# A change to a kernel

A Trainium2 kernel in Tile for eight cores. Each change is traced through the code before it is run; then its result is given, and at the end why.

## The inputs

From the reference program:

~~~python
D_MODEL = 1024
BATCH = 1
SEQ = 512
DEPTH = 2
RMS_EPS = 1e-6
NEG_INF = -1e30
Q_BLOCK = 128
GLA_HEADS = 4
GLA_DK = 64
GLA_DV = 128
GLA_GATE_RANK = 16
GLA_TAU = 16.0
GLA_CHUNK = 64
DSA_HEADS = 4
DSA_HEAD_DIM = 64
IDX_HEADS = 8
IDX_DIM = 32
DSA_TOPK = 256
MLA_HEADS = 4
MLA_Q_RANK = 192
MLA_KV_RANK = 128
MLA_NOPE_DIM = 64
MLA_ROPE_DIM = 32
MLA_V_DIM = 64
MLA_QK_DIM = MLA_NOPE_DIM + MLA_ROPE_DIM
ROPE_THETA = 10000.0
D_FF = 4 * D_MODEL
GLA_WIDTH = GLA_HEADS * GLA_DV
DSA_WIDTH = DSA_HEADS * DSA_HEAD_DIM
MLA_WIDTH = MLA_HEADS * MLA_V_DIM
D_MIX = GLA_WIDTH + DSA_WIDTH + MLA_WIDTH
IN_SPLITS = (
    GLA_HEADS * GLA_DK,
    GLA_HEADS * GLA_DK,
    GLA_WIDTH,
    GLA_WIDTH,
    GLA_GATE_RANK,
    DSA_WIDTH,
    DSA_WIDTH,
    DSA_WIDTH,
    IDX_HEADS * IDX_DIM,
    IDX_DIM,
    IDX_HEADS,
    MLA_Q_RANK,
    MLA_KV_RANK,
    MLA_ROPE_DIM,
)
D_IN = sum(IN_SPLITS)
kernel_name = "hybrid_gla_dsa_mla_parallel_heads"
~~~

The reference program's inputs, by name, type and shape, before any split over the cores:

~~~text
x: bfloat16 [1, 512, 1024]
attn_norm: bfloat16 [2, 1024]
w_in: bfloat16 [2, 1024, 2968]
gla_gate_up: bfloat16 [2, 16, 256]
gla_gate_bias: bfloat16 [2, 256]
gla_out_norm: bfloat16 [2, 4, 128]
dsa_q_norm: bfloat16 [2, 64]
dsa_k_norm: bfloat16 [2, 64]
dsa_out_norm: bfloat16 [2, 4, 64]
mla_q_latent_norm: bfloat16 [2, 192]
mla_kv_latent_norm: bfloat16 [2, 128]
mla_w_uq: bfloat16 [2, 192, 384]
mla_w_ukv: bfloat16 [2, 128, 512]
mla_q_norm: bfloat16 [2, 96]
mla_k_norm: bfloat16 [2, 96]
mla_out_norm: bfloat16 [2, 4, 64]
w_out: bfloat16 [2, 1024, 1024]
mlp_norm: bfloat16 [2, 1024]
w_up: bfloat16 [2, 1024, 4096]
w_down: bfloat16 [2, 4096, 1024]
~~~

## The kernel

This version passes the check below. Parts that the changes do not touch are left out, as marked.

~~~python
import numpy as np
import concourse.bass as bass
from concourse import mybir
ACT = mybir.ActivationFunctionType
ALU = mybir.AluOpType
AX = mybir.AxisListType
F32 = mybir.dt.float32
BF16 = mybir.dt.bfloat16
GROUPS = [list(range(8))]
NEG = -1e30
RING = 7
EPS = 1e-6
def input_shard_spec():
    return {"x": (None, ("core_a", "core_b", "hbm"), None)}
def _const_table():
    c = np.zeros((128, 712), np.float32)
    c[:, 0:128] = np.eye(128)
    i = np.arange(128)
    same = (i[:, None] // 64) == (i[None, :] // 64)
    a, b = i[:, None] % 64, i[None, :] % 64
    c[:, 128:256] = a == b
    c[:, 256:384] = (same & (a <= b)) / 16.0
# ... lines 23 to 48 left out
def kernel(tc, ins, outs):
    nc = tc.nc
    out = outs[0]
    V, S, P, T = nc.vector, nc.scalar, nc.gpsimd, nc.tensor
    ctab = nc.inline_tensor(_const_table(), name="ctab")
    rtab = nc.inline_tensor(_rank_table(), name="rtab")
    A_, B_ = slice(0, 64), slice(64, 128)
# ... lines 56 to 60 left out
    ):
        S.preload_act_table_set("natural_log_exp_and_others")
        def ps(name):
            return pp.tile([128, 512], F32, name=name, tag="ps")
        SHARED = {"sgm", "xg", "rl", "a32", "Lm", "Ld", "rr", "qw0", "qw1", "sqm", "sqd", "EE"}
        ALIAS = {"tmx": "az", "qdh": "pTs", "qmh": "pTs", "XA": "R2", "HA": "R1", "Z": "R1", "aT0": "R2", "aT0_": "pTs", "aT1_": "pTs", "src": "R3", "src0": "R2", "src1": "R3", "OT_hi": "hT_hi", "OT_lo": "hT_lo", "xo0": "iqs", "wt": "ke", "tsw": "la", "xo1": "qkg", "stt": "iqs", "mr": "acc", "st": "qkg", "gx": "qkd", "junk2": "junk"}
        def sb(shape, name, dt=F32, bufs=1):
            if name in SHARED:
                return sp.tile(shape, dt, name=name, tag="t2k", bufs=5)
            return sp.tile(shape, dt, name=name, tag=ALIAS.get(name, name), bufs=bufs)
        pid = nc.sync.partition_id()
        Xb = sb([128, 512], "Xb", BF16)
        xv = ins["x"][0].rearrange("q (h c) -> h q c", h=2)
        nc.sync.dma_start(out=Xb[A_, :], in_=xv[0])
        nc.sync.dma_start(out=Xb[B_, :], in_=xv[1])
        CT = cp.tile([128, 584], F32, name="CT")
        nc.scalar.dma_start(out=CT[:, 0:256], in_=ctab[:, 0:256])
        ident = CT[:, 0:128]
# ... lines 79 to 87 left out
        RT = cp.tile([128, 904], F32, name="RT")
        cm_idx = RT[:, 0:256]
        cmask = RT[:, 256:768]
# ... lines 91 to 94 left out
        identb = cp.tile([128, 128], BF16, name="identb")
        glT = cp.tile([17, 64], F32, name="glT")
        P.memset(glT[:], 1.0)
        def row(name, l, a=None, b=None):
            ap = ins[name][l:l + 1, :] if len(ins[name].shape) == 2 else ins[name][l:l + 1].rearrange("o a b -> o (a b)")
            return ap if a is None else ap[:, a:b]
        def load_small(l, e1, e2, e3):
            g = {}
            small = wp.tile([128, 1920], BF16, name=f"gains{l}", tag="gains")
            def ld(eng, off, rows, n, src):
                dst = small[rows, off:off + n]
                eng.dma_start(out=dst if src.shape[0] == 1 and len(src.shape) == 2 else dst.rearrange("p (a b) -> p a b", a=src.shape[1]),
                              in_=src.partition_broadcast(64) if len(src.shape) == 2 else src.broadcast_to([64] + list(src.shape[1:])))
                return small[:, off:off + n]
            ld(e1, 0, A_, 512, row("attn_norm", l, 0, 512))
            g["attn"] = ld(e1, 0, B_, 512, row("attn_norm", l, 512, 1024))
            ld(e2, 512, A_, 192, row("mla_q_latent_norm", l))
            ld(e2, 512, B_, 128, row("mla_kv_latent_norm", l))
            g["latfull"] = small[:, 512:704]
            ld(e3, 800, A_, 64, row("dsa_q_norm", l))
            g["dsaqk"] = ld(e3, 800, B_, 64, row("dsa_k_norm", l))
            uq0 = wp.tile([128, 384], BF16, name=f"uq0{l}", tag="uq0")
            e3.dma_start(out=uq0[:], in_=ins["mla_w_uq"][l, 0:128, :])
            uq1 = wp.tile([64, 384], BF16, name=f"uq1{l}", tag="uq1")
            e3.dma_start(out=uq1[:], in_=ins["mla_w_uq"][l, 128:192, :])
            ukv = wp.tile([128, 512], BF16, name=f"ukv{l}", tag="ukv")
            e3.dma_start(out=ukv[:], in_=ins["mla_w_ukv"][l])
            ld(e3, 704, A_, 96, row("mla_q_norm", l))
            g["mlaqk"] = ld(e3, 704, B_, 96, row("mla_k_norm", l))
            gu = wp.tile([17, 256], BF16, name=f"gu{l}", tag="gu")
            e3.dma_start(out=gu[0:16, :], in_=ins["gla_gate_up"][l])
            e3.dma_start(out=gu[16:17, :], in_=row("gla_gate_bias", l))
            g["glao"], g["dsao"], g["mlao"], g["mlp"] = small[:, 864:1120], small[:, 1120:1248], small[:, 1248:1376], small[:, 1376:1888]
            def late(e4):
                for e, rows in enumerate((A_, B_)):
                    ld(e4, 864, rows, 256, eo("gla_out_norm", e))
                    ld(e4, 1120, rows, 128, eo("dsa_out_norm", e))
                    ld(e4, 1248, rows, 128, eo("mla_out_norm", e))
                ld(e4, 1376, A_, 512, row("mlp_norm", l, 0, 512))
                ld(e4, 1376, B_, 512, row("mlp_norm", l, 512, 1024))
            def eo(name, e):
                return ins[name][l:l + 1, e::2, :]
            g["late"] = late
            guf = wp.tile([17, 256], F32, name=f"guf{l}", tag="guf")
            GC = wp.tile([128, 96], F32, name=f"GC{l}", tag="GC")
            GS = wp.tile([128, 32], F32, name=f"GS{l}", tag="GS")
            g.update(gu=gu, guf=guf, uq0=uq0, uq1=uq1, ukv=ukv, GC=GC, GS=GS)
            return g
        def prep_small(g):
            P.tensor_copy(g["guf"][:], g["gu"][:])
            mk = g["mlaqk"]
            P.tensor_copy(g["GC"][:, 0:64], mk[:, 0:64])
            P.tensor_tensor(g["GC"][:, 64:96], mk[:, 64:96], ropeC, ALU.mult)
            P.tensor_tensor(g["GS"][:, 0:16], mk[:, 80:96], ropeS[:, 0:16], ALU.mult)
            P.tensor_tensor(g["GS"][:, 16:32], mk[:, 64:80], ropeS[:, 16:32], ALU.mult)
        W = [None, None]
        WIN = (((2320, 2968), (1536, 1808)), ((1808, 2320), (0, 512)), ((512, 1536),))
        def load_in(l, which, gate=None):
            v = ins["w_in"][l].rearrange("(k p) c -> p k c", p=128)
            for i in which:
                t = wp.tile([128, 8, 1024], BF16, name=f"win{l}_{i}", tag="ring", bufs=RING)
                if gate is not None:
                    P.tensor_copy(t[0:1, :, ::512], gate)
                o = 0
                for a, b in WIN[i]:
                    n = 4 if b - a < 300 else 16 if b - a > 1000 else 8
                    for j in range(n):
                        ks = slice(j * 8 // n, j * 8 // n + max(8 // n, 1))
                        if n == 16:
                            c0 = a + j % 2 * 512
                            nc.sync.dma_start(out=t[:, ks, o + c0 - a:o + c0 - a + 512], in_=v[:, ks, c0:c0 + 512])
                            continue
                        nc.sync.dma_start(out=t[:, ks, o:o + b - a], in_=v[:, ks, a:b])
                    W[l].setdefault("win", []).append((t, a, b, o))
                    o += b - a
                    if l == 0 and a == 2320:
                        nc.sync.dma_start(out=RT[:, 0:256], in_=rtab[bass.ds(pid * 128, 128), 0:256])
                if l == 0 and i == 1:
                    nc.sync.dma_start(out=RT[:, 256:904], in_=rtab[bass.ds(pid * 128, 128), 256:904])
        def load_out(l, part=None, gate=None):
            if part in (None, 0):
                W[l]["wout"] = wp.tile([128, 8, 1024], BF16, name=f"wout{l}", tag="ring", bufs=RING)
            t = W[l]["wout"]
            wo = ins["w_out"][l]
            if gate is not None:
                for p0 in (0, 64):
                    P.tensor_copy(t[p0:p0 + 1, 0 if part is None else 4:8, 0:2], gate[p0:p0 + 1, 0:16 if part is None else 8].rearrange("p (a b) -> p a b", b=2))
            if part in (None, 0):
                for k in range(4):
                    nc.sync.dma_start(out=t[:, k, :], in_=wo[128 * k:128 * k + 128])
            if part in (None, 1):
                for j in range(2):
                    for pr in range(2):
                        r0 = 512 + j * 256 + pr * 128
                        nc.sync.dma_start(out=t[pr * 64:pr * 64 + 64, 4 + 2 * j:6 + 2 * j, :], in_=wo[r0:r0 + 128].rearrange("(e d) c -> d e c", e=2))
        def load_mlp_ts(l, gate):
            for key, src in (("up", ins["w_up"][l].rearrange("(k p) (b c) -> b p k c", p=128, b=4)),
                             ("dn", ins["w_down"][l].rearrange("(b k p) c -> b p k c", p=128, b=4))):
                W[l][key] = []
                for c in range(4):
                    t = wp.tile([128, 8, 1024], BF16, name=f"{key}{l}{c}", tag="ring", bufs=RING)
# ... lines 196 to 206 left out
        def load_mlp_tp(l, gate):
            t = wp.tile([128, 8192], BF16, name=f"mlp{l}", tag="ring", bufs=RING)
            P.tensor_copy(t[0:1, ::512], gate)
            up = t[:, 0:4096].rearrange("p (k c) -> p k c", k=8)
            dn = t[:, 4096:8192].rearrange("p (k c) -> p k c", k=4)
            us = ins["w_up"][l][:, bass.ds(pid * 512, 512)].rearrange("(k p) c -> p k c", p=128)
            ds = ins["w_down"][l][bass.ds(pid * 512, 512), :].rearrange("(k p) c -> p k c", p=128)
            for j in range(4):
                nc.sync.dma_start(out=up[:, 2 * j:2 * j + 2, :], in_=us[:, 2 * j:2 * j + 2, :])
            for j in range(4):
                nc.sync.dma_start(out=dn[:, j, :], in_=ds[:, j, :])
            W[l]["up"], W[l]["dn"] = up, dn
        W[0] = load_small(0, nc.scalar, nc.gpsimd, nc.gpsimd)
        nc.scalar.dma_start(out=CT[:, 256:584], in_=ctab[:, 256:584])
        load_in(0, (0, 1, 2))
        W[0]["late"](nc.sync)
        load_out(0, 0)
        V.tensor_copy(identb[:], ident)
        prep_small(W[0])
        X = Xb
        def rstd(ss, shape, scale, name, power=-0.5):
            t = sb(shape, name + "_l", bufs=1)
            r = sb(shape, name + "_r", bufs=1)
            S.activation(t[:], ss, ACT.Ln, bias=eps[0:shape[0]], scale=scale)
            S.activation(r[:], t[:], ACT.Exp, scale=power)
            return r
        def split(hi, lo, src):
            S.copy(hi, src)
            V.tensor_tensor(lo, src, hi, ALU.subtract)
        def norm_T(X, gain, npass, power):
            dt = F32 if npass == 2 else BF16
            xg = sb([128, 512], "xg", dt)
            V.tensor_tensor(xg[:], X[:], gain, ALU.mult)
            junk = sb([128, 512], "junk", BF16)
            ss = sb([128, 1], "ssx")
            S.activation(junk[:], X[:], ACT.Square, accum_out=ss[:])
            tp = pp.tile([128, 512], dt, name="hTps", tag="ps")
            for j in range(4):
                T.transpose(tp[:, j * 128:(j + 1) * 128], xg[:, j * 128:(j + 1) * 128], ident if npass == 2 else identb[:])
            p = ps("ssps")
            T.matmul(p[:, 0:1], lhsT=fold, rhs=ss[:], start=True, stop=True)
            hi = sb([128, 512], "hT_hi", BF16)
            S.copy(hi[:], tp[:])
            parts = [hi]
            if npass == 2:
                lo = sb([128, 512], "hT_lo", BF16)
                V.tensor_tensor(lo[:], tp[:], hi[:], ALU.subtract)
                parts.append(lo)
            r = rstd(p[:, 0:1], [128, 1], 1.0 / 1024, "rx", power)
            return parts, r
        def gather(cc, i, dst, src):
            inc = cc.remote_dma_broadcast_einops(dst, src, remote_sem=cc.sems[i], repeat="R p f -> S p R f")
            cc.wait_inc(cc.sems[i], inc, acquire=[dst])
        def exchange(cc, i, dst, src):
            inc = cc.remote_dma_broadcast_einops(dst, src, remote_sem=cc.sems[i], rearrange="R p S f -> S p R f")
            cc.wait_inc(cc.sems[i], inc, acquire=[dst])
        def warm(n):
            w = pp.tile([128, 512], F32, name="warm", tag="lg", bufs=2)
            for _ in range(n):
                T.matmul(w[:], lhsT=identb[:], rhs=W[1]["mlp"], start=True, stop=True)
        for l in range(2):
            g = W[l]
            mpass = 2 if l == 0 else 1
            IKA = sb([96, 8, 64], "IKA", BF16)
            R1 = sb([128, 8, 384 * mpass], "R1", BF16)[:]
            R2 = sb([128, 8, 256 * mpass], "R2", BF16)
            R3 = sb([128, 8, 258], "R3") if mpass == 2 else sb([128, 8, 260], "R3", BF16)
            ccm = tc.collective(replica_groups=GROUPS, shared_outs=[IKA[:], R1, R2[:], R3[:]], sems=4)
            cc = ccm.__enter__()
            if l == 0:
                MS = tc.manual_schedule(engines={mybir.EngineType.PE, mybir.EngineType.DVE, mybir.EngineType.Activation, mybir.EngineType.Pool})
                MS.__enter__()
            if l == 1:
                prep_small(g)
                warm(6)
            hh, r = norm_T(X, g["attn"], 2, -0.5)
            if l == 1:
                warm(3)
            kc = [slice(j * 128 + half * 64, j * 128 + half * 64 + 64) for half in range(2) for j in range(4)]
            hT = [[p_[:, c] for c in kc] for p_ in hh]
            def wcols(c0, c1, k):
                for t, a, b, o in g["win"]:
                    if a <= c0 and c1 <= b:
                        return t[:, k, o + c0 - a:o + c1 - a]
            def proj(name, a, b, npass=2, mid=None):
                p = ps(name)
                for t in range(npass):
                    for k in range(8):
                        if mid is not None and (t, k) == ((1, 0) if npass == 2 else (0, 4)):
                            mid()
                        st, sp_ = (t == 0 and k == 0), (t == npass - 1 and k == 7)
                        for rows, f in ((A_, a), (B_, b)):
                            rhs = f(k)
                            n = int(np.prod(rhs.shape[1:]))
                            o = p[rows, 0:n]
                            if len(rhs.shape) == 3:
                                o = o.rearrange("p (x y) -> p x y", x=rhs.shape[1])
                            T.matmul(o, lhsT=hT[t][k], rhs=rhs, start=st, stop=sp_)
                return p
            def cols(a, b):
                return lambda k: wcols(a, b, k)
            def heads(a, b, d, e):
                return lambda k: wcols(a, b, k).rearrange("p (x e d) -> p x e d", e=2, d=d)[:, :, e, :]
            n_ = mpass
# ... lines 311 to 315 left out
            IK = sb([96, 64], "IK", BF16)
            S.copy(IK[:], tk[0:96, 0:64])
            iqs = sb([64, 256], "iqs")
            V.tensor_scalar(iqs[:], psI[A_, 0:256], r[A_], None, ALU.mult)
            V.tensor_tensor(IK[32:64, :], tk[32:64, 0:64], IK[32:64, :], ALU.subtract)
            gather(cc, 0, IKA[:], IK[:])
            if l == 1:
                load_in(1, (2,), IKA[0:1, :, 0:2])
            iw2 = sb([128, 8], "iw2")
            V.tensor_scalar(iw2[A_, :], psI[B_, 32:40], r[B_], None, ALU.mult)
            V.tensor_scalar(iw2[B_, :], psI[B_, 32:40], r[B_], None, ALU.mult)
            tq = ps("tq")
            for h in range(8):
                T.transpose(tq[0:32, h * 64:(h + 1) * 64], iqs[:, h * 32:(h + 1) * 32], ident[A_, A_])
            psM = proj("psM", cols(2616, 2808), cols(2808, 2968), n_)
            psD = proj("psD", cols(1552, 1808), cols(1808, 2064), n_)
            junk2 = sb([128, 384], "junk2", BF16)
            IQ = sb([96, 512], "IQ", BF16)
            S.copy(IQ[0:32, :], tq[0:32, :])
            S.copy(IQ[32:64, :], tq[0:32, :])
            V.tensor_tensor(IQ[64:96, :], tq[0:32, :], IQ[0:32, :], ALU.subtract)
            ssl = sb([128, 1], "ssl")
            S.activation(junk2[A_, 0:192], psM[A_, 0:192], ACT.Square, scale=r[A_], accum_out=ssl[A_])
            S.activation(junk2[B_, 0:128], psM[B_, 0:128], ACT.Square, scale=r[B_], accum_out=ssl[B_])
            psDv = psD[:, 0:256].rearrange("p (h d) -> p h d", h=4)
            qkd = sb([128, 4, 64], "qkd")
            V.tensor_tensor(qkd[:], psDv, g["dsaqk"].unsqueeze(1).broadcast_to([128, 4, 64]), ALU.mult)
            rl_ = rstd(ssl[:], [128, 1], invlat, "rlat")
            sc_st = {"acc": cm_idx}
            def score_mm(hp):
                p = ps("idxs")
                for e in range(2):
                    h = hp * 2 + e
                    for kh in range(2):
                        T.matmul(p[kh * 64:kh * 64 + 64, e * 256:(e + 1) * 256], lhsT=IQ[:, h * 64:(h + 1) * 64],
                                 rhs=IKA[:, kh * 4:kh * 4 + 4, :], start=True, stop=True)
                rl = sb([128, 512], "rl")
                S.activation(rl[:], p[:], ACT.Relu)
                return rl
            def score_acc(hp, rl):
                for e in range(2):
                    h = hp * 2 + e
                    na = sb([128, 256], "acc", bufs=3)
                    V.scalar_tensor_tensor(na[:], rl[:, e * 256:(e + 1) * 256], iw2[:, h:h + 1], sc_st["acc"], ALU.mult, ALU.add)
                    sc_st["acc"] = na[:]
# ... lines 361 to 389 left out
            qdh = sb([128, n_, 4, 64], "qdh", BF16, bufs=2)
# ... lines 391 to 417 left out
            tkst = {"i": 0, "cur": acc}
            def step(n=1):
                for _ in range(n):
                    i = tkst["i"]
                    if i >= 16:
                        return
                    V.max(top[:, i * 8:(i + 1) * 8], tkst["cur"])
                    if i < 15:
                        nx = sb([128, 256], "mr", bufs=3)
                        V.match_replace(nx[:], top[:, i * 8:(i + 1) * 8], tkst["cur"], -3e38)
                        tkst["cur"] = nx[:]
                    tkst["i"] += 1
# ... lines 430 to 445 left out
            KW = 128 * n_
# ... lines 447 to 454 left out
            td = pp.tile([128, 512], BF16, name="td", tag="ps")
# ... lines 456 to 461 left out
            qmh = sb([128, n_, 4, 96], "qmh", BF16, bufs=2)
# ... lines 463 to 468 left out
            az = sb([128, 128], "az")
            S.activation(az[:], psZ[:, 0:128], ACT.Abs)
            S.activation(az[:], az[:], ACT.Exp, scale=-1.0)
            S.activation(az[:], az[:], ACT.Ln, bias=one_col)
            S2 = sb([128, 512], "S2")
            for a in range(2):
                for b in range(2):
                    S.copy(S2[a * 64:a * 64 + 64, b * 256:(b + 1) * 256], acc[b * 64:b * 64 + 64])
            psG = proj("psG", heads(0, 512, 64, 0), heads(0, 512, 64, 1), n_)
            step()
            la = sb([128, 128], "la")
            V.scalar_tensor_tensor(la[:], psZ[:, 0:128], 0.0, az[:], ALU.min, ALU.subtract)
            psB = ps("psB")
            T.matmul(psB[:, 0:128], lhsT=tri, rhs=la[:], start=True, stop=True)
# ... lines 483 to 497 left out
            tm = pp.tile([128, 1024], BF16, name="tm", tag="ps")
            def tm_T():
                for h in range(4):
                    for t in range(n_):
                        c0 = (h * n_ + t) * 128
                        T.transpose(tm[0:96, c0:c0 + 128], qmh[:, t, h, :], identb[:])
            psH = proj("psH", heads(512, 1536, 128, 0), heads(512, 1536, 128, 1), n_, tm_T)
            tmv = tm[0:96, 0:4 * KW].rearrange("p (a b e c) -> p a b e c", a=4, b=n_, e=2)
            S.copy(km, tmv[:, :, :, 1, :])
            gather(cc, 1, R1, pay1[:])
            step(1)
            EE = sb([128, 384], "EE")
            S.activation(EE[:, 256:384], psB[:, 128:256], ACT.Exp)
# ... lines 511 to 517 left out
            ke = sb([128, 128], "ke")
            V.scalar_tensor_tensor(ke[:], psG[:, 128:256], r[:], EE[:, 256:384], ALU.mult, ALU.mult)
            qkg = sb([128, 256], "qkg")
# ... lines 521 to 544 left out
            gx = sb([128, 256], "gx")
# ... lines 546 to 571 left out
            wt = sb([128, 2, 8, 8], "wt")
# ... lines 573 to 581 left out
            wl = sb([128, 2, 8], "wl")
            P.tensor_tensor(wl[:], wt[:, :, :, 0], gneg.unsqueeze(1).broadcast_to([128, 2, 8]), ALU.add)
            def logits(kind, pr):
                lg = pp.tile([128, 512], F32, name="lg" + kind, tag="lg", bufs=2) if kind == "d" else ps("lg")
                for e in range(2):
                    o = lg[e * 64:e * 64 + 64, :]
                    h = pr * 2 + e
                    if kind == "d":
                        q = qd[e * 64:e * 64 + 64, pr]
                        k = [R1[e * 64:e * 64 + 64, :, (pr * n_ + t) * 64: (pr * n_ + t) * 64 + 64] for t in range(n_)]
                    else:
                        q = qm[:, h]
                        k = [R1[0:96, :, KW + (h * n_ + t) * 64: KW + (h * n_ + t) * 64 + 64] for t in range(n_)]
                    T.matmul(o, lhsT=q[:, 0, :], rhs=k[0], start=True, stop=n_ == 1)
                    if n_ == 2:
                        T.matmul(o, lhsT=q[:, 0, :], rhs=k[1], start=False, stop=False)
                        T.matmul(o, lhsT=q[:, 1, :], rhs=k[0], start=False, stop=True)
                return lg
            OTh = sb([128, 512], "OT_hi", BF16)
            OTl = sb([128, 512], "OT_lo", BF16) if n_ == 2 else None
            def out_T(c0, srcs):
                n = len(srcs) * 128
                tp = ps("tO")
                for j, o in enumerate(srcs):
                    T.transpose(tp[:, j * 128:(j + 1) * 128], o, ident)
                S.copy(OTh[:, c0:c0 + n], tp[:, 0:n])
                if n_ == 2:
                    V.tensor_tensor(OTl[:, c0:c0 + n], tp[:, 0:n], OTh[:, c0:c0 + n], ALU.subtract)
            def out_mm(pX, ks, last):
                for i, k in enumerate(ks):
                    for t in range(n_):
                        for hf in range(2):
                            T.matmul(pX[hf * 64:hf * 64 + 64, :], lhsT=(OTh, OTl)[t][:, k * 64:(k + 1) * 64], rhs=g["wout"][:, k, hf * 512:(hf + 1) * 512],
                                     start=False, stop=last and i == len(ks) - 1 and t == n_ - 1)
            class Att:
                pass
            def att_soft(kind, lgs, mask, pr, A):
                scale = 0.125 if kind == "d" else 96 ** -0.5
                if pr == 0:
                    A.mx = sb([128, 2], "mx" + kind)
                    A.mn = sb([128, 2], "mn" + kind)
                    A.sm = sb([128, 2], "sm" + kind)
                    A.pb = []
                L = sb([128, 512], "L" + kind)
                V.tensor_tensor_reduce(L[:], lgs[pr][:], mask, 1.0, -3e38, ALU.add, ALU.max, A.mx[:, pr:pr + 1])
                V.tensor_scalar(A.mn[:, pr:pr + 1], A.mx[:, pr:pr + 1], -scale, None, ALU.mult)
                pb = sb([128, 512], "pb", BF16, bufs=2)
                S.activation(pb[:], L[:], ACT.Exp, bias=A.mn[:, pr:pr + 1], scale=scale, accum_out=A.sm[:, pr:pr + 1])
                A.pb.append(pb)
            def att_T(kind, pr, A, eng):
                b0 = 0 if kind == "d" else 64
                tp = pp.tile([128, 1024], BF16, name="pT", tag="ps")
                for s_ in range(8):
                    T.transpose(tp[b0:b0 + 64, s_ * 128:(s_ + 1) * 128], A.pb[pr][:, s_ * 64:(s_ + 1) * 64], identb[:])
                pT = sb([128, 1024], "pTs", BF16, bufs=2)
                if eng == "h":
                    S.copy(pT[b0:b0 + 64, 0:512], tp[b0:b0 + 64, 0:512])
                    V.tensor_copy(pT[b0:b0 + 64, 512:1024], tp[b0:b0 + 64, 512:1024])
                elif eng == "a":
                    S.copy(pT[b0:b0 + 64], tp[b0:b0 + 64])
                else:
                    V.tensor_copy(pT[b0:b0 + 64], tp[b0:b0 + 64])
                return pT
            def att_pv(kind, pr, pT, po):
                b0 = 0 if kind == "d" else 64
                w = 64 * n_
                for s_ in range(8):
                    for e in range(2):
                        h = pr * 2 + e
                        rv = R2[b0:b0 + 64, s_, :].rearrange("p (a b) -> p a b", a=n_)[:, :, h * 64:(h + 1) * 64]
                        T.matmul(po[e * 64:e * 64 + 64, pr * w:pr * w + w].rearrange("p (a b) -> p a b", a=n_),
                                 lhsT=pT[b0:b0 + 64, s_ * 128 + e * 64: s_ * 128 + e * 64 + 64], rhs=rv, start=s_ == 0, stop=s_ == 7)
            def att_y(kind, A, po):
                if n_ == 2:
                    y = sb([128, 2, 64], "y" + kind)
                    V.tensor_reduce(y[:], po[:, 0:256].rearrange("p (x t d) -> p x d t", x=2, t=2), AX.X, ALU.add)
                    A.y = y[:]
                else:
                    y = sb([128, 2, 64], "y" + kind)
                    V.tensor_tensor(y[:], po[:, 0:128].rearrange("p (x d) -> p x d", x=2), A.ri[:].unsqueeze(2).broadcast_to([128, 2, 64]), ALU.mult)
                    A.y = y[:]
                ss = sb([128, 2], "sa" + kind)
                jk = sb([128, 64], "jk")
                for pr in range(2):
                    sc_ = A.ri[:, pr:pr + 1] if n_ == 2 else 1.0
                    V.scalar_tensor_tensor(jk[:], A.y[:, pr, :], sc_, A.y[:, pr, :], ALU.mult, ALU.mult, accum_out=ss[:, pr:pr + 1])
                if n_ == 2:
                    V.tensor_tensor(ss[:], ss[:], A.ri[:], ALU.mult)
                A.ra = rstd(ss[:], [128, 2], 1.0 / 64, "ra" + kind)
            def att_o(kind, A):
                fo = A.ra
                if n_ == 2:
                    fo = sb([128, 2], "fo" + kind)
                    V.tensor_tensor(fo[:], A.ra[:], A.ri[:], ALU.mult)
                gg = g["dsao"] if kind == "d" else g["mlao"]
                O = sb([128, 128], "O" + kind)
                for pr in range(2):
                    V.scalar_tensor_tensor(O[:, pr * 64:pr * 64 + 64], A.y[:, pr, :], fo[:, pr:pr + 1], gg[:, pr * 64:pr * 64 + 64], ALU.mult, ALU.mult)
                return O
            def att_ri(kind, A):
                A.ri = sb([128, 2], "ri" + kind)
                V.reciprocal(A.ri[:], A.sm[:])
            lgm = [logits("m", pr) for pr in range(2)]
            lgd = [logits("d", pr) for pr in range(2)]
            M = Att()
            step(13 - tkst["i"])
            att_soft("m", lgm, cmask, 0, M)
            step()
            att_soft("m", lgm, cmask, 1, M)
            S.activation(wl[:], wl[:], ACT.Exp)
            step()
            tsw = sb([128, 128], "tsw")
            S.copy(tsw[A_, 0:120], top[B_, 0:120])
            S.copy(tsw[B_, 0:120], top[A_, 0:120])
            step(16)
            qws = []
            for e in range(2):
# ... lines 699 to 705 left out
            po = ps("po")
# ... lines 707 to 709 left out
            V.tensor_copy(tsw[B_, 120:128], top[A_, 120:128])
            tmx = sb([128, 128], "tmx")
            thr = sb([128, 1], "thr")
            V.tensor_tensor(tmx[:], top[:], tsw[:, ::-1], ALU.max)
            V.tensor_reduce(thr[:], tmx[:], AX.X, ALU.min)
            V.tensor_scalar(thr[:], thr[:], -1e29, None, ALU.max)
            SM = S2
            V.tensor_scalar(SM[:], S2[:], thr[:], NEG, ALU.is_lt, ALU.mult)
            att_ri("m", M)
            D = Att()
            att_soft("d", lgd, SM[:], 0, D)
            att_soft("d", lgd, SM[:], 1, D)
            psOi = [ps("psOi") for pr in range(2)]
            for m in range(7):
                for pr in range(2):
                    pa = slice(pr * 64, pr * 64 + 64)
                    for e in range(2):
                        T.matmul(psOi[pr][e * 64:e * 64 + 64, 0:128], lhsT=qws[e][pa, m, :], rhs=R3[pa, m, e * 128:(e + 1) * 128], start=m == 0, stop=m == 6)
            att_y("m", M, po)
            for pr in range(2):
                V.tensor_tensor(og[:, pr, :], psOi[pr][:, 0:128], og[:, pr, :], ALU.add)
            sso = sb([128, 2], "sso")
            for pr in range(2):
                V.tensor_tensor_reduce(junk2[:, 0:128], og[:, pr, :], og[:, pr, :], 1.0, 0.0, ALU.mult, ALU.add, sso[:, pr:pr + 1])
            ro = rstd(sso[:], [128, 2], 1.0 / 128, "ro")
            Om = att_o("m", M)
            pd0 = att_T("d", 0, D, "h")
            pd1 = att_T("d", 1, D, "v")
            out_T(384, [Om[:]])
            for pr in range(2):
                V.scalar_tensor_tensor(og[:, pr, :], og[:, pr, :], ro[:, pr:pr + 1], sg[:, pr * 128:pr * 128 + 128], ALU.mult, ALU.mult)
            att_ri("d", D)
            po = ps("po")
            att_pv("d", 0, pd0, po)
            out_T(0, [og[:, 0, :], og[:, 1, :]])
            att_pv("d", 1, pd1, po)
            pX = ps("pX")
            T.matmul(pX[:], lhsT=identb[:] if X.dtype == BF16 else ident, rhs=X[:], start=True, stop=False)
            out_mm(pX, [6, 7], False)
            att_y("d", D, po)
            out_mm(pX, [0, 1, 2, 3], False)
            Od = att_o("d", D)
            out_T(256, [Od[:]])
            out_mm(pX, [4, 5], True)
            if l == 1:
                HA = sb([128, 8, 512], "HA", BF16)
                ccm = tc.collective(replica_groups=GROUPS, shared_outs=[HA[:]], sems=1)
                cc = ccm.__enter__()
            hh, r2 = norm_T(pX, g["mlp"], mpass, -1.0)
            if l == 1:
                warm(14)
            X2 = sb([128, 512], "X", bufs=2)
            V.tensor_copy(X2[:], pX[:])
            X = X2
# ... lines 764 to 768 left out
            if l == 0:
                hT = [[p_[:, c] for c in kc] for p_ in hh]
                load_in(1, (0, 1))
                aT_ = sb([128, 2, 2048], "aT0", BF16)
                aT = [aT_[:, 0, :], aT_[:, 1, :]]
                dt = F32 if mpass == 2 else BF16
                idn = ident if mpass == 2 else identb[:]
                def up(b):
                    p = ps("pU")
                    for t in range(mpass):
                        for k in range(8):
                            for hf in range(2):
                                T.matmul(p[hf * 64:hf * 64 + 64, :], lhsT=hT[t][k], rhs=g["up"][b][:, k, hf * 512:(hf + 1) * 512],
                                         start=(k == 0 and t == 0), stop=(k == 7 and t == mpass - 1))
                    rr = sb([128, 512], "rr")
                    S.activation(rr[:], p[:], ACT.Relu)
                    a32 = sb([128, 512], "a32", dt)
                    V.tensor_tensor(a32[:], rr[:], rr[:], ALU.mult)
                    return a32
                def up_T(b, a32):
                    tp = pp.tile([128, 512], dt, name="tU", tag="ps")
                    for j in range(4):
                        T.transpose(tp[:, j * 128:(j + 1) * 128], a32[:, j * 128:(j + 1) * 128], idn)
                    hi = aT[0][:, b * 512:(b + 1) * 512]
                    S.copy(hi, tp[:])
                    if mpass == 2:
                        V.tensor_tensor(aT[1][:, b * 512:(b + 1) * 512], tp[:], hi, ALU.subtract)
                def down(b):
                    for hf2 in range(2):
                        for j in range(4):
                            for t in range(mpass):
                                for hf in range(2):
                                    T.matmul(pX[hf * 64:hf * 64 + 64, :], lhsT=aT[t][:, b * 512 + j * 128 + hf2 * 64: b * 512 + j * 128 + hf2 * 64 + 64],
                                             rhs=g["dn"][b][:, hf2 * 4 + j, hf * 512:(hf + 1) * 512],
                                             start=(t == 0 and b == 0 and hf2 == 0 and j == 0), stop=(t == mpass - 1 and b == 3 and hf2 == 1 and j == 3))
# ... lines 804 to 815 left out
                X2 = sb([128, 512], "X", bufs=2)
                V.scalar_tensor_tensor(X2[:], pX[:], r2[:], X[:], ALU.mult, ALU.add)
                X = X2
            else:
                gather(cc, 0, HA[:], hh[0][:])
                ccm.__exit__(None, None, None)
                aTs = [sb([128, 2, 512], f"aT{i}_", BF16, bufs=2) for i in range(2)]
                pus = [ps("pU") for f in range(4)]
                for f in range(4):
                    for k in range(8):
                        T.matmul(pus[f][:].rearrange("p (r q) -> p r q", r=8), lhsT=g["up"][:, k, f * 128:(f + 1) * 128], rhs=HA[:, :, kc[k]],
                                 start=k == 0, stop=k == 7)
                    rr = sb([128, 512], "rr")
                    S.activation(rr[:], pus[f][:], ACT.Relu)
                    V.tensor_tensor(aTs[f // 2][:, f % 2, :], rr[:], rr[:], ALU.mult)
                Z = sb([128, 2, 8, 256], "Z", BF16)
                srcs = sb([128, 2, 8, 256], "src", BF16)
                XA = sb([128, 2, 8, 256], "XA", BF16)
                with tc.collective(replica_groups=GROUPS, shared_outs=[Z[:, 0], Z[:, 1], XA[:, 0], XA[:, 1]], sems=4) as cc:
                    for c in range(2):
                        src = srcs[:, c]
                        for r_ in range(4):
                            p = ps("pD")
                            for e in range(2):
                                q0 = (2 * r_ + e) * 64
                                for k in range(4):
                                    for hf in range(2):
                                        T.matmul(p[hf * 64:hf * 64 + 64, e * 256:(e + 1) * 256], lhsT=aTs[k // 2][:, k % 2, q0:q0 + 64],
                                                 rhs=g["dn"][:, k, hf * 512 + c * 256:hf * 512 + c * 256 + 256],
                                                 start=k == 0, stop=k == 3)
                            dst = src[:, 2 * r_:2 * r_ + 2, :]
                            pv_ = p[:].rearrange("p (a b) -> p a b", a=2)
                            if r_ % 2:
                                V.tensor_copy(dst, pv_)
                            else:
                                S.copy(dst, pv_)
                        exchange(cc, c, Z[:, c], src)
                    for c in range(2):
                        cs = slice(c * 256, (c + 1) * 256)
                        pz = ps("pz")
                        for r_ in range(8):
                            T.matmul(pz[:, 0:256], lhsT=identb[:], rhs=Z[:, c, r_, :], start=r_ == 0, stop=r_ == 7)
                        xo = sb([128, 256], f"xo{c}", BF16)
                        V.scalar_tensor_tensor(xo[:], pz[:, 0:256], r2[:], X[:, cs], ALU.mult, ALU.add)
                        gather(cc, 2 + c, XA[:, c], xo[:])
                        ov = out[0].rearrange("(r q) (h c) -> h q r c", r=8, h=2)[:, :, :, cs]
                        nc.sync.dma_start(out=ov[0], in_=XA[0:64, c])
                        nc.scalar.dma_start(out=ov[1], in_=XA[64:128, c])
~~~

## The check

Each version is built for the chip and then run in the instruction-level simulator with its race detector on. The run must end, and the outputs must be finite and agree with the reference within bounds. A version can fail by a data race, a semaphore race, a deadlock, NaN or inf, wrong values, a read of memory that it has not written, or a refusal by the build. The simulator fills memory that was never written with NaN and refuses most reads of bytes that still belong to an earlier tile. Tile gives a tile its slot at its first write; tiles of one tag take their slots in the order in which the code first writes them, while other ready work may be reordered; a deadlock over slots is found when the kernel is built.

## Change 1, to the kernel above

~~~diff
--- before.py
+++ after.py
@@ -63,7 +63,7 @@
         def ps(name):
             return pp.tile([128, 512], F32, name=name, tag="ps")
         SHARED = {"sgm", "xg", "rl", "a32", "Lm", "Ld", "rr", "qw0", "qw1", "sqm", "sqd", "EE"}
-        ALIAS = {"tmx": "az", "qdh": "pTs", "qmh": "pTs", "XA": "R2", "HA": "R1", "Z": "R1", "aT0": "R2", "aT0_": "pTs", "aT1_": "pTs", "src": "R3", "src0": "R2", "src1": "R3", "OT_hi": "hT_hi", "OT_lo": "hT_lo", "xo0": "iqs", "wt": "ke", "tsw": "la", "xo1": "qkg", "stt": "iqs", "mr": "acc", "st": "qkg", "gx": "qkd", "junk2": "junk"}
+        ALIAS = {"Xh": "Xb", "Xl": "hT_lo", "tmx": "az", "qdh": "pTs", "qmh": "pTs", "XA": "R2", "HA": "R1", "Z": "R1", "aT0": "R2", "aT0_": "pTs", "aT1_": "pTs", "src": "R3", "src0": "R2", "src1": "R3", "OT_hi": "hT_hi", "OT_lo": "hT_lo", "xo0": "iqs", "wt": "ke", "tsw": "la", "xo1": "qkg", "stt": "iqs", "mr": "acc", "st": "qkg", "gx": "qkd", "junk2": "junk"}
         def sb(shape, name, dt=F32, bufs=1):
             if name in SHARED:
                 return sp.tile(shape, dt, name=name, tag="t2k", bufs=5)
@@ -219,8 +219,8 @@
         W[0] = load_small(0, nc.scalar, nc.gpsimd, nc.gpsimd)
         nc.scalar.dma_start(out=CT[:, 256:584], in_=ctab[:, 256:584])
         load_in(0, (0, 1, 2))
+        load_out(0, 0)
         W[0]["late"](nc.sync)
-        load_out(0, 0)
         V.tensor_copy(identb[:], ident)
         prep_small(W[0])
         X = Xb
@@ -246,7 +246,11 @@
             p = ps("ssps")
             T.matmul(p[:, 0:1], lhsT=fold, rhs=ss[:], start=True, stop=True)
             hi = sb([128, 512], "hT_hi", BF16)
-            S.copy(hi[:], tp[:])
+            if npass == 1:
+                S.copy(hi[:, 0:256], tp[:, 0:256])
+                S.copy(hi[:, 256:512], tp[:, 256:512])
+            else:
+                S.copy(hi[:], tp[:])
             parts = [hi]
             if npass == 2:
                 lo = sb([128, 512], "hT_lo", BF16)
@@ -282,6 +286,9 @@
             hh, r = norm_T(X, g["attn"], 2, -0.5)
             if l == 1:
                 warm(3)
+                Xh = sb([128, 512], "Xh", BF16)
+                Xl = sb([128, 512], "Xl", BF16)
+                P.tensor_copy(Xh[:], X[:])
             kc = [slice(j * 128 + half * 64, j * 128 + half * 64 + 64) for half in range(2) for j in range(4)]
             hT = [[p_[:, c] for c in kc] for p_ in hh]
             def wcols(c0, c1, k):
@@ -321,6 +328,7 @@
             gather(cc, 0, IKA[:], IK[:])
             if l == 1:
                 load_in(1, (2,), IKA[0:1, :, 0:2])
+                P.tensor_tensor(Xl[:], X[:], Xh[:], ALU.subtract)
             iw2 = sb([128, 8], "iw2")
             V.tensor_scalar(iw2[A_, :], psI[B_, 32:40], r[B_], None, ALU.mult)
             V.tensor_scalar(iw2[B_, :], psI[B_, 32:40], r[B_], None, ALU.mult)
@@ -330,10 +338,14 @@
             psM = proj("psM", cols(2616, 2808), cols(2808, 2968), n_)
             psD = proj("psD", cols(1552, 1808), cols(1808, 2064), n_)
             junk2 = sb([128, 384], "junk2", BF16)
-            IQ = sb([96, 512], "IQ", BF16)
-            S.copy(IQ[0:32, :], tq[0:32, :])
-            S.copy(IQ[32:64, :], tq[0:32, :])
-            V.tensor_tensor(IQ[64:96, :], tq[0:32, :], IQ[0:32, :], ALU.subtract)
+            IQs = []
+            for b in range(2):
+                IQ = sb([96, 256], f"IQ{b}", BF16)
+                tqb = tq[0:32, b * 256:(b + 1) * 256]
+                S.copy(IQ[0:32, :], tqb)
+                S.copy(IQ[32:64, :], tqb)
+                V.tensor_tensor(IQ[64:96, :], tqb, IQ[0:32, :], ALU.subtract)
+                IQs.append(IQ)
             ssl = sb([128, 1], "ssl")
             S.activation(junk2[A_, 0:192], psM[A_, 0:192], ACT.Square, scale=r[A_], accum_out=ssl[A_])
             S.activation(junk2[B_, 0:128], psM[B_, 0:128], ACT.Square, scale=r[B_], accum_out=ssl[B_])
@@ -347,7 +359,7 @@
                 for e in range(2):
                     h = hp * 2 + e
                     for kh in range(2):
-                        T.matmul(p[kh * 64:kh * 64 + 64, e * 256:(e + 1) * 256], lhsT=IQ[:, h * 64:(h + 1) * 64],
+                        T.matmul(p[kh * 64:kh * 64 + 64, e * 256:(e + 1) * 256], lhsT=IQs[h // 4][:, h % 4 * 64:h % 4 * 64 + 64],
                                  rhs=IKA[:, kh * 4:kh * 4 + 4, :], start=True, stop=True)
                 rl = sb([128, 512], "rl")
                 S.activation(rl[:], p[:], ACT.Relu)
@@ -474,6 +486,7 @@
             for a in range(2):
                 for b in range(2):
                     S.copy(S2[a * 64:a * 64 + 64, b * 256:(b + 1) * 256], acc[b * 64:b * 64 + 64])
+            P.tensor_tensor(S2[:], S2[:], cmask, ALU.add)
             psG = proj("psG", heads(0, 512, 64, 0), heads(0, 512, 64, 1), n_)
             step()
             la = sb([128, 128], "la")
@@ -501,7 +514,8 @@
                     for t in range(n_):
                         c0 = (h * n_ + t) * 128
                         T.transpose(tm[0:96, c0:c0 + 128], qmh[:, t, h, :], identb[:])
-            psH = proj("psH", heads(512, 1536, 128, 0), heads(512, 1536, 128, 1), n_, tm_T)
+            tm_T()
+            psH = proj("psH", heads(512, 1536, 128, 0), heads(512, 1536, 128, 1), n_)
             tmv = tm[0:96, 0:4 * KW].rearrange("p (a b e c) -> p a b e c", a=4, b=n_, e=2)
             S.copy(km, tmv[:, :, :, 1, :])
             gather(cc, 1, R1, pay1[:])
@@ -651,7 +665,7 @@
                         rv = R2[b0:b0 + 64, s_, :].rearrange("p (a b) -> p a b", a=n_)[:, :, h * 64:(h + 1) * 64]
                         T.matmul(po[e * 64:e * 64 + 64, pr * w:pr * w + w].rearrange("p (a b) -> p a b", a=n_),
                                  lhsT=pT[b0:b0 + 64, s_ * 128 + e * 64: s_ * 128 + e * 64 + 64], rhs=rv, start=s_ == 0, stop=s_ == 7)
-            def att_y(kind, A, po):
+            def att_y(kind, A, po, fin=True):
                 if n_ == 2:
                     y = sb([128, 2, 64], "y" + kind)
                     V.tensor_reduce(y[:], po[:, 0:256].rearrange("p (x t d) -> p x d t", x=2, t=2), AX.X, ALU.add)
@@ -667,7 +681,9 @@
                     V.scalar_tensor_tensor(jk[:], A.y[:, pr, :], sc_, A.y[:, pr, :], ALU.mult, ALU.mult, accum_out=ss[:, pr:pr + 1])
                 if n_ == 2:
                     V.tensor_tensor(ss[:], ss[:], A.ri[:], ALU.mult)
-                A.ra = rstd(ss[:], [128, 2], 1.0 / 64, "ra" + kind)
+                A.ss = ss[:]
+                if fin:
+                    A.ra = rstd(ss[:], [128, 2], 1.0 / 64, "ra" + kind)
             def att_o(kind, A):
                 fo = A.ra
                 if n_ == 2:
@@ -684,11 +700,14 @@
             lgm = [logits("m", pr) for pr in range(2)]
             lgd = [logits("d", pr) for pr in range(2)]
             M = Att()
-            step(13 - tkst["i"])
+            if n_ == 1:
+                S.activation(wl[:], wl[:], ACT.Exp)
+            step((13 if n_ == 2 else 12) - tkst["i"])
             att_soft("m", lgm, cmask, 0, M)
             step()
             att_soft("m", lgm, cmask, 1, M)
-            S.activation(wl[:], wl[:], ACT.Exp)
+            if n_ == 2:
+                S.activation(wl[:], wl[:], ACT.Exp)
             step()
             tsw = sb([128, 128], "tsw")
             S.copy(tsw[A_, 0:120], top[B_, 0:120])
@@ -712,10 +731,8 @@
             thr = sb([128, 1], "thr")
             V.tensor_tensor(tmx[:], top[:], tsw[:, ::-1], ALU.max)
             V.tensor_reduce(thr[:], tmx[:], AX.X, ALU.min)
-            V.tensor_scalar(thr[:], thr[:], -1e29, None, ALU.max)
             SM = S2
             V.tensor_scalar(SM[:], S2[:], thr[:], NEG, ALU.is_lt, ALU.mult)
-            att_ri("m", M)
             D = Att()
             att_soft("d", lgd, SM[:], 0, D)
             att_soft("d", lgd, SM[:], 1, D)
@@ -725,26 +742,29 @@
                     pa = slice(pr * 64, pr * 64 + 64)
                     for e in range(2):
                         T.matmul(psOi[pr][e * 64:e * 64 + 64, 0:128], lhsT=qws[e][pa, m, :], rhs=R3[pa, m, e * 128:(e + 1) * 128], start=m == 0, stop=m == 6)
-            att_y("m", M, po)
+            att_ri("m", M)
+            att_y("m", M, po, False)
             for pr in range(2):
                 V.tensor_tensor(og[:, pr, :], psOi[pr][:, 0:128], og[:, pr, :], ALU.add)
+            pd0 = att_T("d", 0, D, "h")
             sso = sb([128, 2], "sso")
             for pr in range(2):
                 V.tensor_tensor_reduce(junk2[:, 0:128], og[:, pr, :], og[:, pr, :], 1.0, 0.0, ALU.mult, ALU.add, sso[:, pr:pr + 1])
+            pd1 = att_T("d", 1, D, "v")
+            M.ra = rstd(M.ss, [128, 2], 1.0 / 64, "ram")
             ro = rstd(sso[:], [128, 2], 1.0 / 128, "ro")
             Om = att_o("m", M)
-            pd0 = att_T("d", 0, D, "h")
-            pd1 = att_T("d", 1, D, "v")
-            out_T(384, [Om[:]])
             for pr in range(2):
                 V.scalar_tensor_tensor(og[:, pr, :], og[:, pr, :], ro[:, pr:pr + 1], sg[:, pr * 128:pr * 128 + 128], ALU.mult, ALU.mult)
             att_ri("d", D)
+            pX = ps("pX")
+            for i_, xr in enumerate((X,) if l == 0 else (Xh, Xl)):
+                T.matmul(pX[:], lhsT=identb[:], rhs=xr[:], start=i_ == 0, stop=False)
             po = ps("po")
             att_pv("d", 0, pd0, po)
+            att_pv("d", 1, pd1, po)
+            out_T(384, [Om[:]])
             out_T(0, [og[:, 0, :], og[:, 1, :]])
-            att_pv("d", 1, pd1, po)
-            pX = ps("pX")
-            T.matmul(pX[:], lhsT=identb[:] if X.dtype == BF16 else ident, rhs=X[:], start=True, stop=False)
             out_mm(pX, [6, 7], False)
             att_y("d", D, po)
             out_mm(pX, [0, 1, 2, 3], False)
@@ -752,8 +772,8 @@
             out_T(256, [Od[:]])
             out_mm(pX, [4, 5], True)
             if l == 1:
-                HA = sb([128, 8, 512], "HA", BF16)
-                ccm = tc.collective(replica_groups=GROUPS, shared_outs=[HA[:]], sems=1)
+                HA = sb([128, 2, 8, 256], "HA", BF16)
+                ccm = tc.collective(replica_groups=GROUPS, shared_outs=[HA[:]], sems=2)
                 cc = ccm.__enter__()
             hh, r2 = norm_T(pX, g["mlp"], mpass, -1.0)
             if l == 1:
@@ -817,47 +837,56 @@
                 V.scalar_tensor_tensor(X2[:], pX[:], r2[:], X[:], ALU.mult, ALU.add)
                 X = X2
             else:
-                gather(cc, 0, HA[:], hh[0][:])
+                gather(cc, 0, HA[:, 0], hh[0][:, 0:256])
+                gather(cc, 1, HA[:, 1], hh[0][:, 256:512])
                 ccm.__exit__(None, None, None)
                 aTs = [sb([128, 2, 512], f"aT{i}_", BF16, bufs=2) for i in range(2)]
                 pus = [ps("pU") for f in range(4)]
-                for f in range(4):
-                    for k in range(8):
-                        T.matmul(pus[f][:].rearrange("p (r q) -> p r q", r=8), lhsT=g["up"][:, k, f * 128:(f + 1) * 128], rhs=HA[:, :, kc[k]],
-                                 start=k == 0, stop=k == 7)
-                    rr = sb([128, 512], "rr")
-                    S.activation(rr[:], pus[f][:], ACT.Relu)
-                    V.tensor_tensor(aTs[f // 2][:, f % 2, :], rr[:], rr[:], ALU.mult)
-                Z = sb([128, 2, 8, 256], "Z", BF16)
-                srcs = sb([128, 2, 8, 256], "src", BF16)
-                XA = sb([128, 2, 8, 256], "XA", BF16)
-                with tc.collective(replica_groups=GROUPS, shared_outs=[Z[:, 0], Z[:, 1], XA[:, 0], XA[:, 1]], sems=4) as cc:
-                    for c in range(2):
-                        src = srcs[:, c]
+                for part in range(2):
+                    ks = [k for k in range(8) if kc[k].start // 256 == part]
+                    for f in range(4):
+                        for i_, k in enumerate(ks):
+                            lo_ = kc[k].start - part * 256
+                            T.matmul(pus[f][:].rearrange("p (r q) -> p r q", r=8), lhsT=g["up"][:, k, f * 128:(f + 1) * 128], rhs=HA[:, part, :, lo_:lo_ + 64],
+                                     start=part == 0 and i_ == 0, stop=part == 1 and i_ == 3)
+                        if part:
+                            rr = sb([128, 512], "rr")
+                            S.activation(rr[:], pus[f][:], ACT.Relu)
+                            V.tensor_tensor(aTs[f // 2][:, f % 2, :], rr[:], rr[:], ALU.mult)
+                CS = ((0, 192), (192, 192), (384, 128))
+                Z = sb([128, 4096], "Z", BF16)
+                srcs = sb([128, 4096], "src", BF16)
+                XA = sb([128, 4096], "XA", BF16)
+                def piece(t, c):
+                    c0, w = CS[c]
+                    return t[:, 8 * c0:8 * (c0 + w)].rearrange("p (r c) -> p r c", r=8)
+                with tc.collective(replica_groups=GROUPS, shared_outs=[Z[:], XA[:]], sems=6) as cc:
+                    for c, (c0, w) in enumerate(CS):
+                        src = piece(srcs, c)
                         for r_ in range(4):
                             p = ps("pD")
                             for e in range(2):
                                 q0 = (2 * r_ + e) * 64
                                 for k in range(4):
                                     for hf in range(2):
-                                        T.matmul(p[hf * 64:hf * 64 + 64, e * 256:(e + 1) * 256], lhsT=aTs[k // 2][:, k % 2, q0:q0 + 64],
-                                                 rhs=g["dn"][:, k, hf * 512 + c * 256:hf * 512 + c * 256 + 256],
+                                        T.matmul(p[hf * 64:hf * 64 + 64, e * w:(e + 1) * w], lhsT=aTs[k // 2][:, k % 2, q0:q0 + 64],
+                                                 rhs=g["dn"][:, k, hf * 512 + c0:hf * 512 + c0 + w],
                                                  start=k == 0, stop=k == 3)
                             dst = src[:, 2 * r_:2 * r_ + 2, :]
-                            pv_ = p[:].rearrange("p (a b) -> p a b", a=2)
+                            pv_ = p[:, 0:2 * w].rearrange("p (a b) -> p a b", a=2)
                             if r_ % 2:
                                 V.tensor_copy(dst, pv_)
                             else:
                                 S.copy(dst, pv_)
-                        exchange(cc, c, Z[:, c], src)
-                    for c in range(2):
-                        cs = slice(c * 256, (c + 1) * 256)
+                        exchange(cc, c, piece(Z, c), src)
+                    for c, (c0, w) in enumerate(CS):
+                        cs = slice(c0, c0 + w)
                         pz = ps("pz")
                         for r_ in range(8):
-                            T.matmul(pz[:, 0:256], lhsT=identb[:], rhs=Z[:, c, r_, :], start=r_ == 0, stop=r_ == 7)
-                        xo = sb([128, 256], f"xo{c}", BF16)
-                        V.scalar_tensor_tensor(xo[:], pz[:, 0:256], r2[:], X[:, cs], ALU.mult, ALU.add)
-                        gather(cc, 2 + c, XA[:, c], xo[:])
+                            T.matmul(pz[:, 0:w], lhsT=identb[:], rhs=piece(Z, c)[:, r_, :], start=r_ == 0, stop=r_ == 7)
+                        xo = sb([128, 256], f"xo{c % 2}", BF16)
+                        V.scalar_tensor_tensor(xo[:, 0:w], pz[:, 0:w], r2[:], X[:, cs], ALU.mult, ALU.add)
+                        gather(cc, 3 + c, piece(XA, c), xo[:, 0:w])
                         ov = out[0].rearrange("(r q) (h c) -> h q r c", r=8, h=2)[:, :, :, cs]
-                        nc.sync.dma_start(out=ov[0], in_=XA[0:64, c])
-                        nc.scalar.dma_start(out=ov[1], in_=XA[64:128, c])
+                        nc.sync.dma_start(out=ov[0], in_=piece(XA, c)[0:64])
+                        nc.scalar.dma_start(out=ov[1], in_=piece(XA, c)[64:128])
~~~

### Trace

1. The hunks in order.
- `ALIAS` puts `Xh` on tag `Xb` and `Xl` on tag `hT_lo`.
- `load_out(0, 0)` now precedes `late`.
- The bf16 `norm_T` copies `hi` in two halves.
- Layer 1 forms `Xh` and `Xl` on Pool.
- `IQ` becomes two [96,256] tiles.
- Pool adds `cmask` to `S2`.
- `tm_T()` runs before `psH`.
- `att_y` can defer its `rstd`.
- In layer 1 the `wl` exponential moves earlier and the top-k target goes from 13 to 12.
- The clamp of `thr` is removed, and `att_ri("m")` moves.
- `att_T` for `d` and the opening of `pX` move earlier; `out_T(384)` moves later.
- `HA` becomes [128,2,8,256] with two semaphores.
- The MLP loop is split by part.
- The last exchange and gather become three pieces with six semaphores.

2. `Xh`: does tag `Xb` still hold live bytes? `Xb` is layer 0's `X`. Its last reads are layer 0's identity matmul into `pX` and any other reads before `X = X2`. Layer 1 reads an F32 tile of tag `X`. `P.tensor_copy(Xh[:], X[:])` therefore comes after the readers of `Xb` in code order, and the sizes are equal at 1024 bytes a partition. Closed.

3. `Xl` on `hT_lo`: the layer 1 `norm_T(X, g["attn"], 2, -0.5)` writes `lo` there. `Xl` is first written after `gather(cc, 0, ...)`, whose payload follows `psI`. The later printed projections pass `n_`, which is 1, so they read only `hT[0]`. `OTl` does not exist at `n_ == 1`. Some projections are in lines left out and cannot be judged. In the printed lines `hT_lo` is free by then. Both operations are SBUF to SBUF, so the Trainium skill's PSUM page, which bars GpSimd from PSUM, is respected. The two bf16 parts sum to about 16 bits of `X`, enough beside bf16 weights.

4. `IQ`: `IQs[h // 4][:, h % 4 * 64 : ...]`. h=0 uses tile 0 columns 0:64, h=3 uses 192:256, h=4 uses tile 1 columns 0:64, h=7 uses tile 1 columns 192:256. Each tile has its three bands written at 0:32, 32:64 and 64:96. The two tiles together take the old 1024 bytes.

5. `S2` and the clamp: could a masked key now pass `is_lt`? `acc` starts from `cm_idx`, and `top` comes from `acc`, not from `S2`. A row with few valid keys gets `thr` near -1e30. If both masks hold -1e30 (the table is left out), masked `S2` is -2e30, which is below `thr`, and valid scores are above it. The columns agree: `S2` column is b*256 plus the key offset, and `cmask` covers the same 512 keys. No fault in the printed lines.

6. `tm_T()` before `psH`: `tm` takes its bank ahead of `psH` instead of after its first pass. Both were live together before as well, and `qmh` is already written, so the PE does not wait on a later instruction.

7. Top-k count. `step` writes `top[:, i * 8:(i + 1) * 8]`, one group of eight columns for each trip. In layer 0, `step(13 - i)` brings i to 13, the next `step()` to 14, and the one before `tsw` to 15. Columns 0:120 are then written. In layer 1, `step(12 - i)` brings i to 12, then 13, then 14. Columns 0:112 are written.
The next lines are `S.copy(tsw[A_, 0:120], top[B_, 0:120])` and its mirror, which read 0:120. Is 112:120 written by then? It is group i=14, produced by the `step(16)` that follows both copies in code order. Dependencies follow code order, so the copies do not wait for that later write.

8. Can an earlier count hide this? `step(12 - i)` does nothing for i ≥ 12. With i = 13 already there, the old total would be kept. The printed earlier calls are one `step()` after `psG` and one `step(1)` after `gather(cc, 1, ...)`; others may sit in left-out lines, so i is not fixed by the print. The new target only has an effect for i ≤ 12, and then the total is 14.
In that case the bytes of 112:120 in layer 1's `top` are unwritten under that tile. If `top` is made in each layer through `sb`, its slot carries layer 0's bytes, which the simulator refuses to hand out. The allocation line is left out; a tile shared by both layers would give stale values instead.

9. Attention tail. `att_ri("m", M)` stands just before `att_y("m", M, po, False)`, which uses `A.ri`. `A.ss` is stored, and `M.ra` is formed before `att_o("m", M)`. Vector order is `att_y`, the `og` add, the `pd0` half copy, `sso`, the `pd1` copy, `att_o`. PE order is `psOi`, the transposes, `pX`, both `att_pv`, then `out_T(384)`. Each edge points forward, so no cycle shows. `pX` opens with start=True in its own bank; the `po` and `tO` tiles are other banks, so their `first_mm` clears do not reach it. That is the zero-region rule of the Trainium skill's PSUM page.

10. MLP split. `kc` starts are 0, 128, 256, 384, 64, 192, 320, 448. Part 0 has k = 0, 1, 4, 5 with `lo_` 0, 128, 64, 192; part 1 has k = 2, 3, 6, 7 with the same offsets. Each `pus[f]` starts once at part 0, `i_` 0 and stops at part 1, `i_` 3. Four groups stay open, but in four separate banks. Every byte of `HA` is sent by gather 0 or 1.

11. Last exchange. The pieces are 0:1536, 1536:3072 and 3072:4096, filling 4096 exactly. Columns e*w to (e+1)*w reach at most 384 of 512. Semaphores 0 to 2 serve the exchanges and 3 to 5 the gathers, all distinct. `xo` for c=2 reuses tag `iqs` after c=0's gather, whose read of the source the slot release has to follow.

12. Weighing: the other rearrangements close on printed lines. The one access without a producer is the layer 1 copy of `top[:, 112:120]`, by fixed code order on every schedule whenever fewer than 13 steps precede. The forecast is a refused read of unwritten or former-tile bytes at the `tsw` copies of layer 1, with an unseen larger step count as the main way to escape it.

Verdict before the run: it reads memory that it has not written, or goes out of bounds (chance of passing: 27 in 100).

### Result

The version read memory that it had not written, or went out of bounds.

~~~text
concourse.bass_interp.WorkerFailure: Worker process crashed during simulation: 1 (exit code 1), 5 (exit code 1), 8 (exit code 1)
Worker 1 raised RuntimeError: Attempt to read data for sbuf tensor top_1792 (id: 238) accessed memory that's potentially conflicting with
- top_466 (line 70, id: 69)
(The other workers' errors are in this exception's `raised`, and on stderr.)
~~~

## Trying a fix

Steps 7 and 8 found it: `top_1792` is layer 1's tile and `top_466` layer 0's, whose bytes still fill columns 112:120. A repair can supply group 14 before the `tsw` copies; counting the last `step` up to 15 keeps the new 12.

~~~diff
--- before.py
+++ after.py
@@ -709,5 +709,5 @@
             if n_ == 2:
                 S.activation(wl[:], wl[:], ACT.Exp)
-            step()
+            step(15 - tkst["i"])
             tsw = sb([128, 128], "tsw")
             S.copy(tsw[A_, 0:120], top[B_, 0:120])
~~~

Layer 1 now goes 12, 13, then 15, so columns 0:120 are written before both copies; layer 0 still takes one trip there. `step(16)` keeps group 15. The extra trip rotates the `mr` buffers only as any other trip does, and Vector order stays forward. The remaining risk is a fault that the stop hid in the tail: the attention reordering, the split of `HA`, or the three final pieces. Those closed in the trace, so a pass is more likely. Chance of passing: 85 in 100.

The patched version passed the check.

The run confirms that 15 groups before the copies are enough, and that no fault which the check sees lies behind the first; the patched version was not run on a chip. The patch cures the fault. It keeps the new target of 12 before the first `m` softmax, and gives up only the placing of the 15th group after the `tsw` copies. Another repair would have layer 1 copy only `0:112` before `step(16)` and `112:128` after it, which keeps that placing too; the later copies are only partly printed, and no run tried it. No run tested the other hunks one by one.

## Why change 1 failed

The deciding rule, that the simulator refuses most reads of bytes that still belong to an earlier tile, is stated with the check, and the simulator's message shows it for `top`; the count comes from the code. Before the change the target of 13 and the two single steps gave at least 15 groups in both layers, and the fixed `0:120` needs 15.

A chip would be harmed too: by the code, the copies are not made to wait for group 14, so `tsw` can take stale values there and `thr` can come out wrong (not run).

The trace in hindsight. The forecast was right, and step 7 decided it. Step 8 left two doubts because the earlier calls and the allocation of `top` are not printed. The message, which gives no columns, and the passing run together settle both: at most 14 groups were written before the copy, and `top` is a separate tile in layer 1. Step 3 and step 5 also rested on left-out projections and on the mask table; the patched version keeps both changes, so the check accepts them. Step 6 is loose in one detail: `tm_T` ran after the first pass only in layer 0, while with one pass `mid` ran at `(0, 4)`, halfway through it; the step's conclusion stands.

To carry over. When fewer trips of a loop come before a read, in every layer or in one only, recount how many columns are written at each later read in code order, since a fixed slice such as `0:120` does not shrink with the count.
